# A change to a kernel

A Trainium2 kernel in raw Bass for eight cores. Each change is traced through the code before it is run; then its result is given, and at the end why.

## The inputs

From the reference program:

~~~python
D_MODEL = 1024
BATCH = 8
SEQ = 4096
DEPTH = 2
N_A = DEPTH // 2
N_B = DEPTH - N_A
CONV_WIDTH = 3
N_HEADS = 16
HEAD_DIM = D_MODEL // N_HEADS
D_FF = -(-8 * D_MODEL // (3 * 256)) * 256
Q_BLOCK = 128
N_MOD = 6
LN_EPS = 1e-5
DEEPNORM_ALPHA = (2.0 * DEPTH) ** 0.25
DEEPNORM_BETA = (8.0 * DEPTH) ** -0.25
def setup_inputs(seed: int = 0) -> dict:
    key = jax.random.key(seed)
    ks = jax.random.split(key, 24)
    D, F, H = D_MODEL, D_FF, N_HEADS
    nrm = lambda k, shape, scale: jax.random.normal(k, shape, jnp.float32) * scale
    return {
        "x": nrm(ks[0], (BATCH, SEQ, D), 1.0),
        "c": nrm(ks[1], (BATCH, D), 1.0),
        "w_ada": nrm(ks[2], (DEPTH, D, N_MOD * D), 0.5 * D ** -0.5),
        "b_ada": nrm(ks[3], (DEPTH, N_MOD * D), 0.02),
        "conv_w_in": nrm(ks[4], (N_A, D, 3 * D), D ** -0.5),
        "conv_w": nrm(ks[5], (N_A, CONV_WIDTH, D), CONV_WIDTH ** -0.5),
        "conv_w_out": nrm(ks[6], (N_A, D, D), DEEPNORM_BETA * D ** -0.5),
        "w_ada_kv": nrm(ks[7], (D, 2 * D), 0.5 * D ** -0.5),
        "b_ada_kv": nrm(ks[8], (2 * D,), 0.02),
        "w_k": nrm(ks[9], (D, D), D ** -0.5),
        "w_v": nrm(ks[10], (D, D), DEEPNORM_BETA * D ** -0.5),
        "w_f": nrm(ks[11], (D, H), D ** -0.5),
        "b_f": jax.random.uniform(ks[12], (H,), jnp.float32, 1.0, 5.0),
        "attn_w_q": nrm(ks[13], (N_B, D, D), D ** -0.5),
        "attn_w_o": nrm(ks[14], (N_B, D, D), DEEPNORM_BETA * D ** -0.5),
        "ffn_w_gate": nrm(ks[15], (DEPTH, D, F), D ** -0.5),
        "ffn_w_up": nrm(ks[16], (DEPTH, D, F), D ** -0.5),
        "ffn_w_down": nrm(ks[17], (DEPTH, F, D), DEEPNORM_BETA * F ** -0.5),
        "ln1_g": 1.0 + nrm(ks[18], (DEPTH, D), 0.02),
        "ln1_b": nrm(ks[19], (DEPTH, D), 0.02),
        "ln2_g": 1.0 + nrm(ks[20], (DEPTH, D), 0.02),
        "ln2_b": nrm(ks[21], (DEPTH, D), 0.02),
    }
~~~

## The kernel

This version passes the check below. Parts that the changes do not touch are left out, as marked.

~~~python
import numpy as np
import concourse.bass as bass
import concourse.mybir as mybir
from concourse.bass_utils import run_bass_kernel_spmd
F32 = mybir.dt.float32
BF16 = mybir.dt.bfloat16
AF = mybir.ActivationFunctionType
ALU = mybir.AluOpType
D = 1024
S = 4096
NH = 16
DFF = 2816
NFC = DFF // 128
TT = 512
NT = S // TT
KC = D // 128
# ... lines 17 to 20 left out
def weave(front, back, start, clock):
    for i, _ in enumerate(front):
        clock[0] = i
        if i >= start:
            next(back, None)
# ... lines 26 to 32 left out
def build():
    nc = bass.Bass("TRN2", target_bir_lowering=False)
    pe, act, dve, pool, sp = nc.tensor, nc.scalar, nc.vector, nc.gpsimd, nc.sync
# ... lines 36 to 40 left out
    x = din("x", [S, D])
    cT = din("cT", [128, 8])
    w_ada = din("w_ada", [2, D, 6 * D])
    b_all = din("b_all", [128, 112])
    w_ada_kv = din("w_ada_kv", [D, 2 * D])
    conv_w_in = din("conv_w_in", [D, 3 * D])
    convw = din("convw", [128, 24])
    conv_w_out = din("conv_w_out", [D, D])
    w_k = din("w_k", [D, D])
    w_v = din("w_v", [D, D])
    w_f = din("w_f", [D, NH])
    b_f = din("b_f", [NH, 1])
    w_q = din("w_q", [D, D])
    w_o = din("w_o", [D, D])
    w_gate = din("w_gate", [2, D, DFF])
    w_up = din("w_up", [2, D, DFF])
    w_down = din("w_down", [2, DFF, D])
# ... lines 58 to 60 left out
    out = nc.dram_tensor("out", [S, D], F32, kind="ExternalOutput").ap()
    AXS = [nc.dram_tensor("axs%d" % i, [NT, 128, KC * TT], F32).ap() for i in range(3)]
    HS = [nc.dram_tensor("hs%d" % i, [NT, 128, KC * TT], BF16).ap() for i in range(2)]
    HQd = nc.dram_tensor("hqd", [NT, 128, KC * TT], BF16).ap()
    KSd = nc.dram_tensor("ksd", [NH, 68, S], BF16).ap()
    VSd = nc.dram_tensor("vsd", [NH, 128, S // 128, 128], BF16).ap()
# ... lines 67 to 78 left out
    nbf = A("nbf", [NH, 1], F32)
    epsc = A("epsc", [128, 1], F32)
    onec = A("onec", [128, 1], F32)
    Wf = A("Wf", [128, KC, NH], BF16)
    pv = A("pv", [128, NV * 8], F32)
    carry = A("carry", [128, KC, 2], F32)
    CAR = A("CAR", [NH, 1], F32)
    arena0 = (nc.sbuf_base + 31) // 32 * 32
    def at(name, kb, shape, dt):
        return nc.alloc_sbuf_tensor_at(name, shape, dt, offset=arena0 + int(kb * 1024))
# ... lines 89 to 96 left out
    def flat(t):
        return t[:, :, :].rearrange("p a b -> p (a b)")
# ... lines 99 to 108 left out
    def load_w(key, dst, src):
        i = len(weight_no)
        if i >= 8:
            pool.wait_ge(wt_in[i % 8], 16 * (i // 8))
        pool.dma_start(out=dst, in_=src).then_inc(wt_in[i % 8], 16)
        weight_no[key] = i
# ... lines 115 to 117 left out
    def load_mat(key, dst, src):
        for q in range(4):
            load_w((key, q), dst[:, :, q * 256:(q + 1) * 256],
# ... lines 121 to 127 left out
    def rbank(key):
        return banks[place[key] % 6]
# ... lines 130 to 151 left out
    c_a_out = [sem("c_aout%d" % i) for i in range(3)]
    c_h_out = sem("c_hout")
# ... lines 154 to 165 left out
        sp.dma_start(out=KB0[h % 3][:, :], in_=KSd[h, :, 0:TT]).then_inc(k0_in[h % 3], 16)
        sp.dma_start(out=VB0[h % 3][:, :, :], in_=VSd[h, :, 0:TT // 128, :]).then_inc(v0_in[h % 3], 16)
    Wq = at("Wq", 28, [128, KC, D], BF16)
    Wo = at("Wo", 144, [128, KC, D], BF16)
    def stage_conv():
# ... lines 171 to 174 left out
        XT = at("XT", 92, [128, 4, D], F32)
# ... lines 176 to 181 left out
        AXs = [at("AX%d" % i, (162, 178, 146)[i], [128, KC, TT], F32) for i in range(3)]
# ... lines 183 to 191 left out
        xT = sem("xT")
# ... lines 193 to 239 left out
        def load_x(t):
            if t > 0:
                sp.wait_ge(xT, 8 * t)
            sp.dma_start(out=XT[:, :, :], in_=x[t * TT:(t + 1) * TT, :].rearrange("(s p) d -> p s d", p=128)
                         ).then_inc(x_in, 16)
        def store(t):
            sp.wait_ge(lno, 8 * t + 8)
            sp.dma_start(out=AXS[0][t], in_=flat(AXs[t % 3])).then_inc(c_a_out[t % 3], 16)
            sp.dma_start(out=HS[0][t], in_=flat(H2)).then_inc(c_h_out, 16)
        def sp_prog():
            for o, i in ((ident, ident_in), (lnvt, lnv), (cvw, convw), (cin, cT), (nbf, b_f), (bT, b_all)):
                sp.dma_start(out=o[:, :], in_=i).then_inc(c_in, 16)
            load_x(0)
            for i in range(16):
                load_ada(i)
            load_x(1)
            wait_w(sp, ("Win", 3, 0))
            for i in range(16, 28):
                load_ada(i)
            load_x(2)
            for i in range(28, NADA):
                load_ada(i)
            for t in range(2, NT):
                store(t - 2)
                if t + 1 < NT:
                    load_x(t + 1)
        def pool_prog():
            pool.dma_start(out=maskb[:, :], in_=mask_in[:, 0:128]).then_inc(m_in, 16)
            pool.dma_start(out=Wf[:, :, :], in_=w_f.rearrange("(kc p) n -> p kc n", p=128)).then_inc(wf_in, 16)
            pool.wait_ge(ada_acc, 11)
            for mm in range(4):
                for part in PARTS:
                    load_w(("Win", mm, part), Win[:, mm, part, :, :],
                           conv_w_in[:, part * D + mm * 256:part * D + (mm + 1) * 256].rearrange(
                               "(kc p) n -> p kc n", p=128))
            for mm in range(4):
                load_w(("Wout", mm), Wout[:, mm, :, :],
                       conv_w_out[:, mm * 256:(mm + 1) * 256].rearrange("(kc p) n -> p kc n", p=128))
            pool.wait_ge(ada_ev, 6)
            for n in range(7):
                load_gate_up(0, n)
# ... lines 281 to 296 stand in the diff
                pe.wait_ge(x_in, 16 * (t + 1))
            pe_wait_bank(("cx", t, ch))
            for s_ in range(4):
                ins = pe.transpose(rbank(("cx", t, ch))[:, s_ * 128:(s_ + 1) * 128],
                                   XT[:, s_, ch * 128:(ch + 1) * 128], ident[:, :])
            ins.then_inc(xT, 1)
        def pe_ada(v):
            pe.wait_ge(ada_acc, 8 * v + 8)
            if v > 0:
                pe.wait_ge(ada_ev, v)
            if v == 5:
                pe.wait_ge(lnr, 1)
            for j in range(8):
                ins = pe.matmul(banks[7][:, v * 8 + j:v * 8 + j + 1], acc[v % 2][:, j * 128:(j + 1) * 128], onec[:, :],
                                start=True, stop=True)
            ins.then_inc(ada_sum, 1)
        def pe_mean(t):
            pe.wait_ge(rb_r, 8 * t + 8)
            if t > 0:
                pe.wait_ge(cen, 8 * t)
            for m in range(KC):
                ins = pe.matmul(banks[6][:, :], onesb[:, :], RB[:, m, :], start=(m == 0), stop=(m == KC - 1))
            ins.then_inc(mean_s, 1)
        def pe_var(t):
            pe.wait_ge(sq_s, 8 * t + 8)
            if t > 0:
                pe.wait_ge(lnr, 2 * t)
            if t < 2:
                pe.wait_ge(ada_ev, 5 + t)
            for m in range(KC):
                ins = pe.matmul(banks[7][:, :], onesb[:, :], RB[:, m, :], start=(m == 0), stop=(m == KC - 1))
            ins.then_inc(var_s, 1)
        def pe_prog():
# ... lines 330 to 335 left out
            for t in range(NT):
                pe.wait_ge(h_s, 8 * t + 8)
                for m in range(KC):
                    for part in PARTS:
# ... lines 340 to 343 left out
                        for kc in range(KC):
                            ins = pe.matmul(rbank(key)[:, :], Win[:, m // 2, part, kc, (m % 2) * 128:(m % 2) * 128 + 128],
# ... lines 346 to 356 left out
                for m in range(KC):
# ... lines 358 to 362 left out
                    for kc in range(KC):
                        ins = pe.matmul(rbank(("co", t, m))[:, :], Wout[:, m // 2, kc, (m % 2) * 128:(m % 2) * 128 + 128],
# ... lines 365 to 377 left out
        def act_transposed(t, ch):
            ax = AXs[t % 3]
            if ch == 0 and t >= 3:
                act.wait_ge(c_a_out[t % 3], 16 * (t // 3))
            act.wait_ge(xT, 8 * t + ch + 1)
            key = ("cx", t, ch)
            if t > 0:
                act.activation(out=H[:, ch, :], in_=rbank(key)[:, :], func=AF.Identity,
                               scale=pvec(0)[:, ch:ch + 1], bias=mvec(0, 0)[:, ch:ch + 1]).then_inc(h_s, 1)
            act.activation(out=ax[:, ch, :], in_=rbank(key)[:, :], func=AF.Copy, scale=ALPHA).then_inc(xT_used, 1)
        def act_rstd(t):
# ... lines 389 to 391 left out
            act.activation(out=RS[:, :], in_=banks[7][:, :], func=AF.Ln, scale=1.0 / D,
# ... lines 393 to 395 left out
        def act_square(t, m):
            act.wait_ge(cen, 8 * t + m + 1)
            act.activation(out=RB[:, m, :], in_=AXs[t % 3][:, m, :], func=AF.Square).then_inc(sq_s, 1)
        def act_affine(t, m):
            ax = AXs[t % 3]
            hA, hB, aG, aB = pvec(3), pvec(4), pvec(1), pvec(2)
            act.wait_ge(nrm, 8 * t + m + 1)
            if m == 0 and t > 0:
                act.wait_ge(c_h_out, 16 * t)
# ... lines 405 to 408 left out
        def act_prog():
# ... lines 410 to 414 left out
            for t in range(NT):
                for m in range(KC):
# ... lines 417 to 420 left out
                    act.activation(out=VSb[n % 2][:, :], in_=rbank(("ci", t, m, 2))[:, :],
# ... lines 422 to 434 left out
                for m in range(KC):
                    act.wait_ge(y_used, 8 * t + m + 1)
                    act.activation(out=RB[:, m, :], in_=AXs[t % 3][:, m, :], func=AF.Copy).then_inc(rb_r, 1)
# ... lines 438 to 469 left out
        def dve_chain(t, m):
# ... lines 471 to 475 left out
            dve.tensor_tensor(out=u[:, 2:TT + 2], in0=rbank(("ci", t, m, 1))[:, :], in1=VSb[n % 2][:, :],
# ... lines 477 to 491 left out
            dve.tensor_tensor(out=Z[:, m, :], in0=rbank(("ci", t, m, 0))[:, :], in1=cv[:, :],
                              op=ALU.mult).then_inc(z_done, 1)
        def dve_center(t, m):
            ax = AXs[t % 3]
            if m == 0:
                dve.wait_ge(mean_s, t + 1)
            dve.scalar_tensor_tensor(out=ax[:, m, :], in0=banks[6][:, :], scalar=-1.0 / D, in1=ax[:, m, :],
                                     op0=ALU.mult, op1=ALU.add).then_inc(cen, 1)
        def dve_norm(t, m):
            ax = AXs[t % 3]
# ... lines 502 to 504 left out
        def dve_prog():
# ... lines 506 to 526 left out
            for ch in range(KC):
                dve.wait_ge(xT_used, ch + 1)
                dve.tensor_scalar(out=H[:, ch, :], in0=AXs[0][:, ch, :], scalar1=pvec(15)[:, ch:ch + 1],
                                  scalar2=mvec(0, 0)[:, ch:ch + 1], op0=ALU.mult, op1=ALU.add).then_inc(h_s, 1)
            dve.wait_ge(ini_s, 4)
            for t in range(NT):
# ... lines 533 to 552 left out
                    dve.wait_ge(ada_ev, 5)
                    pv_second_norm(0)
                    dve.wait_ge(pv_s, npv[0])
                if t == 2:
                    dve_ada_out(5)
                for m in range(KC):
                    dve.wait_ge(yc, 8 * t + m + 1)
                    dve.scalar_tensor_tensor(out=AXs[t % 3][:, m, :], in0=rbank(("co", t, m))[:, :],
                                             scalar=g1[:, m:m + 1], in1=AXs[t % 3][:, m, :],
                                             op0=ALU.mult, op1=ALU.add).then_inc(y_used, 1)
                    if t > 0 and m > 0:
                        dve_norm(t - 1, m - 1)
                        if m == KC - 1:
                            dve_norm(t - 1, m)
        def dve_tail():
            yield
            for m in range(0, KC, 2):
                dve_center(NT - 1, m)
                dve_center(NT - 1, m + 1)
                yield
            for _ in range(3):
                yield
            for m in range(0, KC, 2):
                dve_norm(NT - 1, m)
                dve_norm(NT - 1, m + 1)
                yield
        def sp_next():
            sp.wait_ge(bcv, 24 * NT)
            sp.wait_ge(xT, 8 * NT)
            sp.wait_ge(c_h_out, 16)
# ... lines 583 to 588 stand in the diff
            sp.wait_ge(c_h_out, 16 * NT)
            yield
        pool_prog()
        sp_prog()
        pe_prog()
        act_prog()
# ... lines 595 to 607 stand in the diff
        if name not in ffn_sems:
            ffn_sems[name] = sem("f_" + name)
        return ffn_sems[name]
    def stage_ffn(l, ax_in, h_in, ax_dst, gvec, aG, aB, final, before):
# ... lines 612 to 618 stand in the diff
        RS = at(q + "RS", (194, 200)[l], [128, TT], F32)
        SQ = at(q + "SQ", (196, 202)[l], [128, TT], F32)
        OS = [at(q + "OS%d" % i, 192 + 2 * i, [128, 512], F32) for i in range(2)] if final else []
        OL = [at("OL%d" % i, 2 * i, [128, 512], F32) for i in range(8)] if final else []
        def o_buf(t, n):
            return OL[n] if t == NT - 1 else OS[n % 2]
        macc = [at("macc%d" % i, 190 + 2 * i, [128, 512], F32) for i in range(2)] if not final else []
        mring = [at("mring%d" % i, 198 + 2 * i, [128, 512], F32) for i in range(3)] if not final else []
        h_ld = [fsem("h_ld%d" % i) for i in range(2)]
        a_ld = fsem("a_ld")
        gate_s = fsem("gate")
        up_s = fsem("up")
        sl_s = fsem("silu")
        g_s = fsem("g")
        yc = fsem("yc")
        y_used = fsem("y_used")
        acc_s = fsem("acc")
        sq_s = fsem("sq")
        mean_s = fsem("mean")
        cen = fsem("cen")
        var_s = fsem("var")
        lnr = fsem("lnr")
        nrm = fsem("nrm")
        lno = fsem("lno")
        a_out = fsem("aout")
        oT = fsem("oT")
        os_act = fsem("os_act")
        os_dve = fsem("os_dve")
        o_out = [fsem("oout%d" % i) for i in range(2)]
        ring_in = [fsem("ring_in%d" % i) for i in range(3)]
# ... lines 649 to 651 left out
        NPIECE = 0 if final else 128
# ... lines 653 to 662 left out
        def half_at(t, f):
            s = NFC * (t - 1) + f - 9
            return s // 8 if t >= 1 and s >= 0 and s % 8 == 0 and s < NPIECE else -1
        while final and len(rot) % 6:
            take(("none",))
        freed["none"] = lambda: None
        for t in range(NT):
            for f in range(NFC):
# ... lines 671 to 674 left out
                if final and t > 0 and f >= 19:
                    take(("fo", t - 1, 2 * (f - 19)))
                    take(("fo", t - 1, 2 * (f - 19) + 1))
            if final and t > 0:
                take(("fo", t - 1, 6))
                take(("fo", t - 1, 7))
            for m in range(KC):
                take(("fd", l, t, m))
        if final:
# ... lines 684 to 690 left out
        freed["fg"] = lambda l_, t, f: pe.wait_ge(sl_s, NFC * (NT * l_ + t) + f + 1)
        freed["fu"] = lambda l_, t, f: pe.wait_ge(g_s, NFC * (NT * l_ + t) + f + 1)
        freed["fd"] = lambda l_, t, m: pe.wait_ge(y_used, KC * (NT * l_ + t) + m + 1)
        if not final:
            freed["fa"] = lambda h: pe.wait_ge(half_ev, h + 1)
        else:
            freed["fo"] = free_fo
        def pe_front(t):
            h = Hs[t % 2]
            pe.wait_ge(h_ld[t % 2], 16 * ((T0 + t) // 2 + 1))
            for f in range(NFC):
                for k in range(2):
                    key = (("fg", "fu")[k], l, t, f)
                    if t == 0 and f % 2 == 0:
                        wait_w(pe, ("gu", l, f + k))
                    if t == 0 and final and f == 2 and k == 0:
                        pe.wait_ge(ot_s, NT * NH)
                    pe_wait_bank(key)
                    for kc in range(KC):
                        ins = pe.matmul(rbank(key)[:, :], W1[l][:, f // 2 * 2 + k, kc, (f % 2) * 128:(f % 2) * 128 + 128],
                                        h[:, kc, :], start=(kc == 0), stop=(kc == KC - 1))
                    ins.then_inc((gate_s, up_s)[k], 1)
                hf = half_at(t, f)
                if hf >= 0:
                    pe_wait_bank(("fa", hf))
                    pe.wait_ge(ring_acc, 8 * hf + 8)
                    for j in range(4):
                        ins = pe.matmul(rbank(("fa", hf))[:, j:j + 1], macc[hf % 2][:, j * 128:(j + 1) * 128], onec[:, :],
                                        start=True, stop=True)
                    ins.then_inc(half_sum, 1)
                yield
        def pe_down(t):
            for m in range(KC):
                pe_wait_bank(("fd", l, t, m))
                for f in range(NFC):
                    if m == 0 and f in (0, NFC - 2, NFC - 1):
# ... lines 727 to 733 stand in the diff
            h = Hs[t % 2]
            yield
            pe.wait_ge(acc_s, A0[t] + 10)
            if t > 0:
                pe.wait_ge(cen, 8 * (T0 + t))
            pe.matmul(banks[6][:, :], onesb[:, :], h[:, 0, :], start=True, stop=False)
            pe.matmul(banks[6][:, :], onesb[:, :], h[:, 1, :], start=False, stop=True).then_inc(mean_s, 1)
            yield
            for _ in range(KC + 1):
                yield
            if t > 0:
                pe.wait_ge(lnr, 2 * (T0 + t))
            if t < NT - 1:
                pe.wait_ge(acc_s, A0[t] + 28)
                pe.matmul(banks[7][:, :], onesb[:, :], h[:, 2, :], start=True, stop=False)
                pe.matmul(banks[7][:, :], onesb[:, :], h[:, 3, :], start=False, stop=True).then_inc(var_s, 1)
            else:
                for m in range(KC):
                    pe.wait_ge(sq_s, KC * l + m + 1)
                    ins = pe.matmul(banks[7][:, :], onesb[:, :], h[:, m, :], start=(m == 0), stop=(m == KC - 1))
                ins.then_inc(var_s, 1)
            yield
            for _ in range(6):
                yield
            if final:
                for n in range(8):
                    s_, half = n // 2, n % 2
                    if n < 2:
                        pe.wait_ge(lno, 8 * (T0 + t) + 4 + 4 * half)
                    pe_wait_bank(("fo", t, n))
                    for k in range(4):
                        ins = pe.transpose(rbank(("fo", t, n))[:, k * 128:(k + 1) * 128],
                                           AX[:, half * 4 + k, s_ * 128:(s_ + 1) * 128], ident[:, :])
# ... lines 767 to 769 left out
        def act_front(t):
            for f in range(NFC):
                n = NFC * (T0 + t) + f
# ... lines 773 to 775 left out
                act.activation(out=SL[n % 2][:, :], in_=rbank(("fg", l, t, f))[:, :], func=AF.Silu).then_inc(sl_s, 1)
                yield
        def act_back(t):
            yield
            yield
            for m in range(KC):
                if t == NT - 1:
                    act.wait_ge(cen, 8 * (T0 + t) + m + 1)
                    act.activation(out=Hs[t % 2][:, m, :], in_=AX[:, m, :], func=AF.Square).then_inc(sq_s, 1)
# ... lines 785 to 789 left out
            act.activation(out=RS[:, :], in_=banks[7][:, :], func=AF.Ln, scale=1.0 / D,
# ... lines 791 to 795 left out
            for m in range(KC):
                act.wait_ge(nrm, 8 * (T0 + t) + m + 1)
                act.activation(out=AX[:, m, :], in_=AX[:, m, :], func=AF.Identity,
# ... lines 799 to 803 left out
            if final:
                for n in range(0, 8, 2):
# ... lines 806 to 809 left out
                    act.activation(out=o_buf(t, n)[:, :], in_=rbank(("fo", t, n))[:, :], func=AF.Copy).then_inc(os_act, 1)
# ... lines 811 to 824 left out
        def dve_front(t):
            for f in range(NFC):
                n = NFC * (T0 + t) + f
                if final and t == 0 and f == 8:
# ... lines 829 to 833 left out
                dve.tensor_tensor(out=Gt[:, f, :], in0=rbank(("fu", l, t, f))[:, :], in1=SL[n % 2][:, :],
                                  op=ALU.mult).then_inc(g_s, 1)
                if t >= 1 and NFC * (t - 1) + f < NPIECE:
                    dve_piece(NFC * (t - 1) + f)
                hf = half_at(t, f)
                if hf >= 0:
                    c0 = half_cols(hf)
                    dve.wait_ge(half_sum, hf + 1)
                    dve.tensor_tensor(out=modT[:, c0:c0 + 4], in0=rbank(("fa", hf))[:, 0:4], in1=bT[:, c0:c0 + 4],
                                      op=ALU.add).then_inc(half_ev, 1)
                if not final and t == NT - 1 and f == 0:
# ... lines 845 to 857 left out
        def dve_down(t):
            a0 = A0[t]
            dve.wait_ge(a_ld, 16 * (T0 + t + 1))
            for m in range(KC):
                dve.wait_ge(yc, 8 * (T0 + t) + m + 1)
                dve.scalar_tensor_tensor(out=AX[:, m, :], in0=rbank(("fd", l, t, m))[:, :], scalar=gvec[:, m:m + 1],
                                         in1=AX[:, m, :], op0=ALU.mult, op1=ALU.add).then_inc(y_used, 1)
                if m > 0:
# ... lines 866 to 868 left out
                    dve.tensor_tensor(out=RS[:, :], in0=AX[:, 0, :] if m == 1 else RS[:, :], in1=AX[:, m, :],
                                      op=ALU.add).then_inc(acc_s, 1)
            dve_two_terms(RS, Hs[t % 2], 0, a0 + 7)
        def dve_back(t):
# ... lines 873 to 876 left out
            for m in range(KC):
                dve.scalar_tensor_tensor(out=AX[:, m, :], in0=banks[6][:, :], scalar=-1.0 / D, in1=AX[:, m, :],
# ... lines 879 to 885 left out
                dve.tensor_tensor(out=RS[:, :] if m == 0 else SQ[:, :], in0=AX[:, m, :], in1=AX[:, m, :],
# ... lines 887 to 896 left out
            for m in range(KC):
                dve.tensor_tensor(out=AX[:, m, :], in0=AX[:, m, :], in1=RS[:, :], op=ALU.mult).then_inc(nrm, 1)
# ... lines 899 to 902 left out
            if final:
                for n in range(1, 8, 2):
                    i = 8 * t + n
                    dve.wait_ge(oT, i + 1)
                    if i >= 2 and t < NT - 1:
                        dve.wait_ge(o_out[1], 16 * (i // 2))
                    dve.tensor_copy(out=o_buf(t, n)[:, :], in_=rbank(("fo", t, n))[:, :]).then_inc(os_dve, 1)
                    yield
        def load_h(t):
            if t >= 2:
                sp.wait_ge(var_s, T0 + t - 1)
            sp.dma_start(out=flat(Hs[t % 2]), in_=h_in[t]).then_inc(h_ld[t % 2], 16)
        def store(t):
            sp.wait_ge(lno, 8 * (T0 + t) + 8)
            sp.dma_start(out=ax_dst[t], in_=flat(AX)).then_inc(a_out, 16)
        def pool_prog():
            if not final:
                for p in range(NPIECE):
                    if p >= 3:
                        pool.wait_ge(ring_acc, p - 2)
                    pool.dma_start(out=mring[p % 3][:, :], in_=half_src(p)).then_inc(ring_in[p % 3], 16)
            else:
                for t in range(NT):
                    for n in range(8):
                        s_, half = n // 2, n % 2
                        r0 = t * TT + s_ * 128
                        pool.wait_ge((os_act, os_dve)[half], 4 * t + n // 2 + 1)
                        pool.dma_start(out=out[r0:r0 + 128, half * 512:(half + 1) * 512],
                                       in_=o_buf(t, n)[:, :]).then_inc(o_out[half], 16)
                pool.wait_ge(o_out[0], 16 * 4 * NT)
                pool.wait_ge(o_out[1], 16 * 4 * NT)
        def sp_prog():
# ... lines 935 to 946 stand in the diff
                if not final:
                    store(t - 1)
                    sp.wait_ge(a_out, 16 * t)
                else:
                    sp.wait_ge(oT, 8 * t)
                sp.dma_start(out=flat(AX), in_=ax_in[t]).then_inc(a_ld, 16)
        pool_prog()
        sp_prog()
        for t in range(NT):
            weave(pe_front(t), pe_back(t - 1) if t > 0 else before[0](), 1, now)
            pe_down(t)
        for t in range(NT):
            weave(act_front(t), act_back(t - 1) if t > 0 else before[1](), 1, now)
        for t in range(NT):
            weave(dve_front(t), dve_back(t - 1) if t > 0 else before[2](), 1, now)
            dve_down(t)
        if final:
            for back in (pe_back, act_back, dve_back):
                for _ in back(NT - 1):
                    pass
            return None
        def sp_next():
            sp.wait_ge(up_s, NFC * NT)
            sp.wait_ge(a_out, 16 * 2)
            yield
            sp.wait_ge(yc, KC * NT)
            yield
            store(NT - 1)
            sp.wait_ge(a_out, 16 * NT)
            yield
        return (lambda: pe_back(NT - 1)), (lambda: act_back(NT - 1)), (lambda: dve_back(NT - 1)), sp_next, up_s, yc
# ... lines 978 to 992 stand in the diff
        hk_act = sem("hk_act")
        hk_dve = sem("hk_dve")
        hq_act = sem("hq_act")
        hq_dve = sem("hq_dve")
        hq_out = [sem("hq_out%d" % i) for i in range(2)]
        f_s = sem("k_f")
        lf_s = sem("k_lf")
        nf_s = sem("k_nf")
        fb_s = sem("k_fb")
        fb_out = sem("k_fbout")
        k_s = sem("k_k")
        kev_act = sem("k_kev_act")
        kev_dve = sem("k_kev_dve")
        k_out = [sem("k_kout%d" % i) for i in range(2)]
        v_s = sem("k_v")
        vev_act = sem("k_vev_act")
        vev_dve = sem("k_vev_dve")
        v_out = [sem("k_vout%d" % i) for i in range(3)]
        one_s = sem("k_one")
        init_s = sem("k_init")
        kvA, kvB = pvec(14), kvvec(0)
        qA, qB = pvec(13), mvec(1, 0)
        KS4 = KSd[:, 0:64, :].rearrange("(pr a) d t -> a d pr t", a=2)
        VS4 = VSd.rearrange("h p j c -> p h j c")
        for c in range(NT):
            take(("kf", c))
            for pr in range(KC):
                take(("kk", c, pr))
            for n in range(8):
                take(("kv", c, n))
# ... lines 1023 to 1031 left out
        def pe_tile(c):
            HKV = HKVs[c % 2]
# ... lines 1034 to 1038 left out
            for kc in range(KC):
                ins = pe.matmul(rbank(("kf", c))[0:NH, :], Wf[:, kc, :], HKV[:, kc, :], start=(kc == 0), stop=(kc == KC - 1))
            ins.then_inc(f_s, 1)
            yield
            for pr in range(KC):
                if c == 0 and pr % 2 == 0:
                    wait_w(pe, ("Wk", pr // 2))
                pe_wait_bank(("kk", c, pr))
                for kc in range(KC):
                    ins = pe.matmul(rbank(("kk", c, pr))[:, :], Wk[:, kc, pr * 128:(pr + 1) * 128], HKV[:, kc, :],
                                    start=(kc == 0), stop=(kc == KC - 1))
                ins.then_inc(k_s, 1)
                yield
            if c == 0:
                for q in range(4):
                    wait_w(pe, ("Wv", q))
            for n in range(8):
                s_, half = n // 2, n % 2
                pe_wait_bank(("kv", c, n))
                for kc in range(KC):
                    ins = pe.matmul(rbank(("kv", c, n))[:, :], HKV[:, kc, s_ * 128:(s_ + 1) * 128],
                                    Wv[:, kc, half * 512:(half + 1) * 512], start=(kc == 0), stop=(kc == KC - 1))
                ins.then_inc(v_s, 1)
                yield
        def act_hkv(c):
            AX, HKV = AXs[c % 2], HKVs[c % 2]
            act.wait_ge(a_ld[c % 2], 16 * (c // 2 + 1))
            if c >= 2:
                act.wait_ge(v_s, 8 * (c - 1))
            for ch in range(0, KC, 1 if c == 0 else 2):
                act.activation(out=HKV[:, ch, :], in_=AX[:, ch, :], func=AF.Identity,
                               scale=kvA[:, ch:ch + 1], bias=kvB[:, ch:ch + 1]).then_inc(hk_act, 1)
        def act_hq(c):
            if c >= 2:
                act.wait_ge(hq_out[c % 2], 16 * (c // 2))
            for ch in range(0, KC, 2):
# ... lines 1075 to 1082 stand in the diff
            act.activation(out=LF[:, :], in_=rbank(("kf", c))[0:NH, :], func=AF.Exp, scale=-1.0,
                           bias=nbf[:, 0:1]).then_inc(lf_s, 1)
            act.wait_ge(lf_s, 2 * c + 1)
            act.activation(out=LF[:, :], in_=LF[:, :], func=AF.Ln, bias=1.0).then_inc(lf_s, 1)
            act_hq(c)
            yield
            if c >= 2:
                act.wait_ge(k_out[c % 2], 32 * (c // 2))
            for pr in range(0, KC, 2):
                act.wait_ge(k_s, 8 * c + pr + 1)
                act.activation(out=KTs[c % 2][:, pr, :], in_=rbank(("kk", c, pr))[:, :],
# ... lines 1094 to 1099 stand in the diff
                if v < 3:
                    act.wait_ge(one_s, 3)
                else:
                    act.wait_ge(v_out[v % 3], 16 * (v // 3))
                act.activation(out=VST[v % 3][:, 0:8, 0:64],
                               in_=rbank(("kv", c, n))[:, :].rearrange("p (h d) -> p h d", d=64),
                               func=AF.Copy).then_inc(vev_act, 1)
                yield
                yield
        def dve_hkv(c):
            AX, HKV = AXs[c % 2], HKVs[c % 2]
            dve.wait_ge(a_ld[c % 2], 16 * (c // 2 + 1))
            if c >= 2:
                dve.wait_ge(v_s, 8 * (c - 1))
            for ch in range(1, KC, 2):
                dve.tensor_scalar(out=HKV[:, ch, :], in0=AX[:, ch, :], scalar1=kvA[:, ch:ch + 1],
                                  scalar2=kvB[:, ch:ch + 1], op0=ALU.mult, op1=ALU.add).then_inc(hk_dve, 1)
        def dve_hq(c):
            dve.wait_ge(a_ld[c % 2], 16 * (c // 2 + 1))
            if c == 0:
                dve.wait_ge(f_s, 1)
            if c >= 2:
                dve.wait_ge(hq_out[c % 2], 16 * (c // 2))
            for ch in range(1, KC, 2):
                dve.tensor_scalar(out=HQs[c % 2][:, ch, :], in0=AXs[c % 2][:, ch, :], scalar1=qA[:, ch:ch + 1],
                                  scalar2=qB[:, ch:ch + 1], op0=ALU.mult, op1=ALU.add).then_inc(hq_dve, 1)
        def dve_gate(c):
            dve.wait_ge(lf_s, 2 * c + 2)
            dve.wait_ge(init_s, 3 + c)
            if c > 0:
                dve.wait_ge(fb_s, 5 * c)
            dve.tensor_tensor_scan(out=NF[:, :], data0=ONE16[:, :], data1=LF[:, :], initial=CAR[:, 0:1],
                                   op0=ALU.mult, op1=ALU.add).then_inc(nf_s, 1)
            dve.wait_ge(nf_s, c + 1)
            dve.tensor_copy(out=CAR[:, 0:1], in_=NF[:, TT - 1:TT]).then_inc(init_s, 1)
            if c > 0:
                dve.wait_ge(fb_out, 16 * c)
            dve.tensor_copy(out=FB4[:, 1, :], in_=NF[:, :]).then_inc(fb_s, 1)
            dve.wait_ge(fb_s, 5 * c + 1)
            dve.tensor_tensor(out=NR[:, :], in0=NF[:, :], in1=FB4[:, 1, :], op=ALU.subtract).then_inc(fb_s, 1)
            dve.wait_ge(fb_s, 5 * c + 2)
            dve.tensor_copy(out=FB4[:, 2, :], in_=NR[:, :]).then_inc(fb_s, 1)
            dve.wait_ge(fb_s, 5 * c + 3)
            dve.tensor_tensor(out=NR[:, :], in0=NR[:, :], in1=FB4[:, 2, :], op=ALU.subtract).then_inc(fb_s, 1)
            dve.wait_ge(fb_s, 5 * c + 4)
            dve.tensor_copy(out=FB4[:, 3, :], in_=NR[:, :]).then_inc(fb_s, 1)
        def dve_tile(c):
            if c == 0:
# ... lines 1148 to 1155 stand in the diff
            if c >= 2:
                dve.wait_ge(k_out[c % 2], 32 * (c // 2))
            for pr in range(1, KC, 2):
                yield
# ... lines 1160 to 1165 stand in the diff
                v = 4 * c + n // 2
                dve.wait_ge(v_s, 8 * c + n + 1)
                if v < 3:
                    dve.wait_ge(one_s, 3)
                else:
                    dve.wait_ge(v_out[v % 3], 16 * (v // 3))
                dve.tensor_copy(out=VST[v % 3][:, 8:16, 0:64],
                                in_=rbank(("kv", c, n))[:, :].rearrange("p (h d) -> p h d", d=64)).then_inc(vev_dve, 1)
        def pool_prog():
            pool.wait_ge(up_done, NFC * NT)
            load_mat("Wk", Wk, w_k)
            load_mat("Wv", Wv, w_v)
            load_mat("Wq", Wq, w_q)
            pool.wait_ge(down_done, KC * NT)
            for i in range(3):
                pool.memset(VST[i][:, :, 64:128], 1.0).then_inc(one_s, 1)
            load_mat("Wo", Wo, w_o)
            for c in range(NT):
                pool.wait_ge(hq_act, 4 * c + 4)
                pool.wait_ge(hq_dve, 4 * c + 4)
                pool.dma_start(out=HQd[c], in_=flat(HQs[c % 2])).then_inc(hq_out[c % 2], 16)
                pool.wait_ge(fb_s, 5 * c + 5)
                pool.dma_start(out=KSd[:, 64:68, c * TT:(c + 1) * TT], in_=FB4[:, :, :]).then_inc(fb_out, 16)
            for q in range(4):
                wait_w(pool, ("Wq", q))
                wait_w(pool, ("Wo", q))
            pool.wait_ge(fb_out, 16 * NT)
            for i in range(2):
                pool.wait_ge(hq_out[i], 16 * (NT // 2))
        def sp_prog():
            ends = before[3]()
            for c in range(2):
                next(ends)
                sp.dma_start(out=flat(AXs[c]), in_=AXS[1][c]).then_inc(a_ld[c], 16)
            for c in range(NT):
                if c == 2:
                    next(ends)
# ... lines 1203 to 1213 left out
                if c + 2 < NT:
# ... lines 1215 to 1218 left out
                    sp.dma_start(out=flat(AXs[c % 2]), in_=AXS[1][c + 2]).then_inc(a_ld[c % 2], 16)
# ... lines 1220 to 1239 left out
        act_hkv(0)
# ... lines 1241 to 1243 left out
    def stage_attn(v_done, v_stored, f_stored, k_stored, hq_stored, hk_act, hk_dve, vev_act, vev_dve):
        ax_stored = fsem("aout")
        AX = at("AXa", 160, [128, KC, TT], F32)
        HQs = [at("HQ%d" % i, 16 * i, [128, KC, TT], BF16) for i in range(2)]
        QTs = [at("QT%d" % i, (92, 116)[i], [68, NH, TT], BF16) for i in range(2)]
# ... lines 1249 to 1257 left out
        a_ld = sem("a_ald")
# ... lines 1259 to 1283 left out
        for c in range(NT):
            base.append(base[-1] + NH * NG[c])
# ... lines 1286 to 1306 left out
        def at_slot(c, s):
            return base[c] + 1 + s * (NH * NG[c] - 4) // 144
        def at_q(c, k):
            if c == 0:
                return 1 + k * (NH * NG[0] - 4) // 64
            return at_slot(c, k if k < 32 else 72 + k if k < 48 else 80 + k)
        def at_y(c, k):
            if c + 1 == NT:
                return 1 + k // 8 if k < 64 else 9 if k < 72 else 16
            if c + 2 == NT:
                return base[c + 1] + 8 + k * (NH * NG[c + 1] - 80) // 80 + (24 if k >= 72 else 0)
# ... lines 1318 to 1354 left out
        def pe_front(c):
            pe.wait_ge(hq_ld[c % 2], 16 * (c // 2 + 1))
            HQ = HQs[c % 2]
# ... lines 1358 to 1392 left out
        def pe_score(c, h, k, i):
            g = NH * c + h
            if k == 0:
                if c == 0:
                    pe.wait_ge(k0_in[h % 3], 16 * (h // 3 + 1))
                else:
                    pe.wait_ge(k_in[(g - NH) % 3], 16 * ((g - NH) // 3 + 1))
# ... lines 1400 to 1407 left out
            kb = KB[(g - NH) % 3] if c else KB0[h % 3]
# ... lines 1409 to 1414 left out
        def pe_value(c, h, k, i):
            g = NH * c + h
            if k == 0:
                if c == 0:
                    pe.wait_ge(v0_in[h % 3], 16 * (h // 3 + 1))
                else:
                    pe.wait_ge(v_in[(g - NH) % 3], 16 * ((g - NH) // 3 + 1))
# ... lines 1422 to 1424 left out
            o, vb = banks[4 + g % 2], VB[(g - NH) % 3] if c else VB0[h % 3]
# ... lines 1426 to 1439 left out
        def pe_prog():
# ... lines 1441 to 1444 left out
            for i in range(base[NT] + TURN):
# ... lines 1446 to 1452 left out
                next(bg)
            flush(bg)
        def beside(back, front):
            going = []
            while now[0] < base[NT] + TURN or going:
# ... lines 1458 to 1461 left out
                going = [g for g in going if next(g, 1) is None]
# ... lines 1463 to 1478 left out
        def act_back(c):
# ... lines 1480 to 1483 left out
            act.activation(out=RS[:, :], in_=sbank(("var", c, 0))[:, :], func=AF.Ln, scale=1.0 / D,
# ... lines 1485 to 1489 left out
        def act_prog():
            bg = beside(act_back, act_front)
            for i in range(base[NT]):
                now[0] = i
                act_exp(*locate(i), i)
                next(bg)
            flush(bg)
        def dve_head(c, h, i):
            g = NH * c + h
# ... lines 1499 to 1524 left out
        def dve_back(c):
            for m in range(KC):
                yield from until(at_y(c, 8 * m + 7))
                if m == 0:
                    dve.wait_ge(a_ld, 16 * c + 16)
# ... lines 1530 to 1532 left out
                dve.scalar_tensor_tensor(out=AX[:, m, :], in0=sbank(("y", c, m))[:, :], scalar=g1[:, m:m + 1],
                                         in1=AX[:, m, :], op0=ALU.mult, op1=ALU.add).then_inc(y_used, 1)
                dve.wait_ge(y_used, 8 * c + m + 1)
                dve.tensor_copy(out=H4[:, m, :], in_=AX[:, m, :]).then_inc(rb_r, 1)
            for m in range(KC):
                yield from until(at_y(c, 71) + 2 + (m * STEP[c + 1] if c + 1 < NT else m // 2))
                if m == 0:
                    dve.wait_ge(mean_s, c + 1)
                    dve.tensor_scalar(out=MN[:, :], in0=sbank(("mean", c, 0))[:, :], scalar1=-1.0 / D, scalar2=None,
                                      op0=ALU.mult).then_inc(mn_s, 1)
                    dve.wait_ge(mn_s, c + 1)
                dve.tensor_tensor(out=AX[:, m, :], in0=AX[:, m, :], in1=MN[:, :], op=ALU.add).then_inc(cen, 1)
                dve.wait_ge(cen, 16 * c + 2 * m + 1)
                dve.tensor_tensor(out=H4[:, m, :], in0=AX[:, m, :], in1=AX[:, m, :], op=ALU.mult).then_inc(cen, 1)
            hA, hB, aG, aB = pvec(8), pvec(9), pvec(6), pvec(7)
            for m in range(KC):
# ... lines 1549 to 1552 left out
                dve.tensor_tensor(out=AX[:, m, :], in0=AX[:, m, :], in1=RS[:, :], op=ALU.mult).then_inc(nrm, 1)
                dve.wait_ge(nrm, n + 1)
                dve.tensor_scalar(out=H4[:, m, :], in0=AX[:, m, :], scalar1=hA[:, m:m + 1], scalar2=hB[:, m:m + 1],
# ... lines 1556 to 1558 left out
                dve.tensor_scalar(out=AX[:, m, :], in0=AX[:, m, :], scalar1=aG[:, m:m + 1], scalar2=aB[:, m:m + 1],
                                  op0=ALU.mult, op1=ALU.add).then_inc(lno, 1)
        def dve_prog():
# ... lines 1562 to 1564 left out
            for i in range(base[NT] + TURN):
# ... lines 1566 to 1570 left out
                next(bg)
            flush(bg)
        def sp_prog():
# ... lines 1574 to 1576 left out
            for g in (*range(3, 6), *range(NH, NH + 3), *range(6, NH), *range(NH + 3, NT * NH)):
                c, h = g // NH, g % NH
                b = g - 3
                if not NH <= g < NH + 3:
                    sp.wait_ge(pv_s, base[b // NH] + (b % NH + 1) * NG[b // NH])
# ... lines 1582 to 1585 left out
                sp.dma_start(out=KB[(g - NH) % 3][:, 0:n], in_=KSd[h, :, 0:n]).then_inc(k_in[(g - NH) % 3], 16)
                sp.dma_start(out=VB[(g - NH) % 3][:, 0:n // 128, :], in_=VSd[h, :, 0:n // 128, :]).then_inc(v_in[(g - NH) % 3], 16)
        def load_hq(c):
            if c > 1:
                pool.wait_ge(q_s, 8 * (c - 1))
            pool.dma_start(out=flat(HQs[c % 2]), in_=HQd[c]).then_inc(hq_ld[c % 2], 16)
# ... lines 1592 to 1598 left out
        def store(c):
            pool.wait_ge(lno, 8 * c + 8)
            pool.dma_start(out=AXS[2][c], in_=flat(AX)).then_inc(a_out, 16)
            pool.dma_start(out=HS[1][c], in_=flat(H4)).then_inc(h_out, 16)
        def pool_prog():
# ... lines 1604 to 1610 left out
            pool.dma_start(out=flat(AX), in_=AXS[1][0]).then_inc(a_ld, 16)
# ... lines 1612 to 1614 left out
            for c in range(NT):
# ... lines 1616 to 1619 left out
                if c == NT - 1:
# ... lines 1621 to 1624 left out
                    for n in range(4):
                        load_down(1, n)
                if c > 0:
                    store(c - 1)
                    pool.wait_ge(a_out, 16 * c)
                    pool.dma_start(out=flat(AX), in_=AXS[1][c]).then_inc(a_ld, 16)
# ... lines 1631 to 1633 left out
            for n in range(4, 11):
                load_down(1, n)
# ... lines 1636 to 1651 left out
    ends = stage_conv()
    ends = stage_ffn(0, AXS[0], HS[0], AXS[1], mvec(0, 5), pvec(11), pvec(12), False, ends)
    ends = stage_attn(*stage_kv(ends))
    stage_ffn(1, AXS[2], HS[1], None, mvec(1, 5), lvec(2, 1), lvec(3, 1), True, ends)
# ... lines 1656 to 1663 left out
def kernel(x, c, w_ada, b_ada, conv_w_in, conv_w, conv_w_out, w_ada_kv, b_ada_kv,
# ... lines 1665 to 1676 left out
    shared = {
        "w_ada": f(w_ada), "b_all": f(b_all), "w_ada_kv": f(w_ada_kv),
        "conv_w_in": f(conv_w_in)[0], "convw": f(convw), "conv_w_out": f(conv_w_out)[0],
        "w_k": f(w_k), "w_v": f(w_v), "w_f": f(w_f), "b_f": f(b_f).reshape(NH, 1),
# ... lines 1681 to 1692 left out
    return np.stack([np.asarray(r["out"], dtype=np.float32).reshape(S, D) for r in res.results], axis=0)
~~~

## The check

Each version is built for the chip and then run in the instruction-level simulator with its race detector on. The run must end, and the outputs must be finite and agree with the reference within bounds. A version can fail by a data race, a semaphore race, a deadlock, NaN or inf, wrong values, a read of memory that it has not written, or a refusal by the build. The simulator fills memory that was never written with NaN and refuses most reads of bytes that still belong to an earlier tile.

## Change 1, to the kernel above

~~~diff
--- before.py
+++ after.py
@@ -281,16 +281,16 @@
             pool.wait_ge(c_a_out[2], 16 * 2)
             for n in range(4):
                 load_down(0, n)
+            pool.wait_ge(xT, 8 * NT)
+            for n in range(4, 8):
+                load_down(0, n)
             pool.wait_ge(bcv, 24 * NT)
             for n in range(7, 22):
                 if n == 19:
                     pool.wait_ge(yc, 8 * NT)
                 load_gate_up(0, n)
-            for n in range(4, 11):
-                if n == 4:
-                    pool.wait_ge(c_a_out[0], 16 * 3)
-                if n == 8:
-                    pool.wait_ge(c_a_out[1], 16 * 3)
+            pool.wait_ge(c_a_out[1], 16 * 3)
+            for n in range(8, 11):
                 load_down(0, n)
         def pe_transposes(t, ch):
             if ch == 0:
@@ -583,6 +583,9 @@
             sp.wait_ge(c_a_out[0], 16)
             yield
             store(NT - 2)
+            sp.wait_ge(c_a_out[0], 16 * 3)
+            sp.wait_ge(c_h_out, 16 * 2)
+            yield
             store(NT - 1)
             for i, n in enumerate((3, 3, 2)):
                 sp.wait_ge(c_a_out[i], 16 * n)
@@ -595,13 +598,14 @@
         dve_prog()
         return pe_tail, act_tail, dve_tail, sp_next
     W1 = [at("f%d_W1" % l, 0, [128, 22, KC, 256], BF16) for l in range(2)]
-    Wd = [at("f%d_Wd" % l, (146, 92)[l], [128, NFC, D], BF16) for l in range(2)]
+    Wd = [[at("f%d_Wd%d" % (l, i), ((146, 92, 178), (92, 108, 124))[l][i], [128, (8, 8, 6)[i], D], BF16) for i in range(3)]
+          for l in range(2)]
     def load_gate_up(l, n):
         src = (w_gate, w_up)[n % 2][l]
         load_w(("gu", l, n), W1[l][:, n, :, :],
                src[:, (n // 2) * 256:(n // 2) * 256 + 256].rearrange("(kc p) n -> p kc n", p=128))
     def load_down(l, n):
-        load_w(("dn", l, n), Wd[l][:, 2 * n:2 * n + 2, :],
+        load_w(("dn", l, n), Wd[l][n // 4][:, 2 * n % 8:2 * n % 8 + 2, :],
                w_down[l][n * 256:(n + 1) * 256, :].rearrange("(f p) n -> p f n", p=128))
     ffn_sems = {}
     def fsem(name):
@@ -612,7 +616,7 @@
         T0 = NT * l
         A0 = [28 * t + l * (28 * NT - 18) for t in range(NT)]
         q = "f%d_" % l
-        AX = at(q + "AX", (92, 160)[l], [128, KC, TT], F32)
+        AX = at(q + "AX", (162, 160)[l], [128, KC, TT], F32)
         Hs = [at(q + "H%d" % i, ((108, 116), (184, 176))[l][i], [128, KC, TT], BF16) for i in range(2)]
         Gt = at(q + "G", (124, 136)[l], [128, NFC, TT], BF16)
         SL = [at(q + "SL%d" % i, 88 + 2 * i, [128, TT], F32) for i in range(2)]
@@ -727,7 +731,7 @@
                         pe.wait_ge(g_s, NFC * (T0 + t) + (f + 1 if f else NFC - 2))
                     if t == 0 and m == 0 and f % 2 == 0:
                         wait_w(pe, ("dn", l, f // 2))
-                    ins = pe.matmul(rbank(("fd", l, t, m))[:, :], Wd[l][:, f, m * 128:(m + 1) * 128], Gt[:, f, :],
+                    ins = pe.matmul(rbank(("fd", l, t, m))[:, :], Wd[l][f // 8][:, f % 8, m * 128:(m + 1) * 128], Gt[:, f, :],
                                     start=(f == 0), stop=(f == NFC - 1))
                 ins.then_inc(yc, 1)
         def pe_back(t):
@@ -935,12 +939,11 @@
             ends = before[3]()
             next(ends)
             load_h(0)
+            next(ends)
+            sp.dma_start(out=flat(AX), in_=ax_in[0]).then_inc(a_ld, 16)
             if not final:
-                sp.dma_start(out=flat(AX), in_=ax_in[0]).then_inc(a_ld, 16)
-            next(ends)
+                next(ends)
             load_h(1)
-            if final:
-                sp.dma_start(out=flat(AX), in_=ax_in[0]).then_inc(a_ld, 16)
             for t in range(1, NT):
                 if t + 1 < NT:
                     load_h(t + 1)
@@ -978,15 +981,15 @@
     def stage_kv(before):
         Wk = at("Wk", 44, [128, KC, D], BF16)
         Wv = at("Wv", 60, [128, KC, D], BF16)
-        AXs = [at("AXk%d" % i, (0, 160)[i], [128, KC, TT], F32) for i in range(2)]
+        AXs = [at("AXk%d" % i, (0, 92)[i], [128, KC, TT], F32) for i in range(2)]
         HKVs = [at("HKV%d" % i, (16, 76)[i], [128, KC, TT], BF16) for i in range(2)]
-        HQs = [at("HQk%d" % i, (176, 108)[i], [128, KC, TT], BF16) for i in range(2)]
+        HQs = [at("HQk%d" % i, (184, 108)[i], [128, KC, TT], BF16) for i in range(2)]
         KTs = [at("KT%d" % i, (84, 136)[i], [128, KC, TT], BF16) for i in range(2)]
         VST = [at("VST%d" % i, 124 + 4 * i, [128, NH, 128], BF16) for i in range(3)]
         LF = at("LF", 198, [NH, TT], F32)
         NF = at("NF", 200, [NH, TT], F32)
         NR = at("NR", 202, [NH, TT], F32)
-        ONE16 = at("ONE16", 184, [NH, TT], F32)
+        ONE16 = at("ONE16", 192, [NH, TT], F32)
         FB4 = at("FB4", 24, [NH, 4, TT], BF16)
         up_done, down_done = before[4], before[5]
         a_ld = [sem("k_ald%d" % i) for i in range(2)]
@@ -1075,8 +1078,6 @@
                 act.activation(out=HQs[c % 2][:, ch, :], in_=AXs[c % 2][:, ch, :], func=AF.Identity,
                                scale=qA[:, ch:ch + 1], bias=qB[:, ch:ch + 1]).then_inc(hq_act, 1)
         def act_tile(c):
-            if c + 1 < NT:
-                act_hkv(c + 1)
             act.wait_ge(f_s, c + 1)
             if c > 0:
                 act.wait_ge(nf_s, c)
@@ -1094,6 +1095,8 @@
                                func=AF.Copy).then_inc(kev_act, 1)
                 yield
                 yield
+            if c + 1 < NT:
+                act_hkv(c + 1)
             for n in range(0, 8, 2):
                 v = 4 * c + n // 2
                 act.wait_ge(v_s, 8 * c + n + 1)
@@ -1148,8 +1151,6 @@
                 dve.memset(ONE16[:, :], 1.0).then_inc(init_s, 1)
                 dve.memset(CAR[:, :], 0.0).then_inc(init_s, 1)
                 dve.memset(FB4[:, 0, :], -1.0).then_inc(init_s, 1)
-            if c + 1 < NT:
-                dve_hkv(c + 1)
             dve_hq(c)
             yield
             dve_gate(c)
@@ -1160,6 +1161,8 @@
                 yield
                 dve.wait_ge(k_s, 8 * c + pr + 1)
                 dve.tensor_copy(out=KTs[c % 2][:, pr, :], in_=rbank(("kk", c, pr))[:, :]).then_inc(kev_dve, 1)
+            if c + 1 < NT:
+                dve_hkv(c + 1)
             for n in range(1, 8, 2):
                 yield
                 yield
~~~

### Trace

1. Hunks in order.
 - Conv `pool_prog`: `load_down(0, 4..7)` moves ahead of `bcv`, behind `xT >= 64`; pieces 8..10 keep `c_a_out[1] >= 48`; the `c_a_out[0]` wait goes.
 - Conv `sp_next`: one more `yield`, after waits `c_a_out[0] >= 48` and `c_h_out >= 32`.
 - `Wd` becomes three tensors per layer; `load_down` and the `pe_down` operand are re-indexed.
 - `f0_AX` moves from 92 to 162 KiB.
 - FFN `sp_prog`: the AX load follows the second `next(ends)`; layer 0 has a third.
 - KV: `AXk1` 160→92, `HQk0` 176→184, `ONE16` 184→192.
 - `act_hkv(c+1)` and `dve_hkv(c+1)` move behind the K evictions.

2. Index arithmetic. `Wd[l][n // 4][:, 2 * n % 8:2 * n % 8 + 2, :]` parses as `(2*n) % 8`. n=0 gives part 0 rows 0..1, n=5 part 1 rows 2..3, n=10 part 2 rows 4..5 of 6. The reader `Wd[l][f // 8][:, f % 8, ...]` at f=0, 10, 21 takes part 0 row 0, part 1 row 2, part 2 row 5. These match.

3. Layer 0 map. Part 0 takes 16 KiB at 146..162, part 1 92..108, part 2 12 KiB at 178..190. AX is 162..178, H 108..124, Gt 124..146, macc 190..194, RS 194, SQ 196, mring 198..204. Nothing overlaps. Layer 1 parts are 92, 108 and 124..136, the old contiguous range.

4. Does part 1 land on live XT (92..108)? XT is read only by `pe.transpose(... XT[:, s_, ...])`, whose last of each four does `then_inc(xT, 1)`. Eight per tile makes 64 at tile 7, channel 7; the Trainium skill's TensorE page has MATMULs completing in program order, so 64 means every read ended. `XT[:, :, :]` fills the whole 16 KiB, so another conv buffer there could only live after tile 7; some conv allocations are left out, and no printed line shows one.

5. Can the new pool wait block? `xT` 64 needs `load_x(7)`, which SP issues at t=6 after `store(4)`. That depends on no pool load past Wout. `wait_w` goes by key through `weight_no`, so reordering changes only i, and `load_w` waits `16 * (i // 8)` before reusing a semaphore. Each increment remains attributable.

6. Dropped `c_a_out[0]` wait. It guarded 162..178, conv AX0 (tiles 0, 3, 6). The new writer there is SP's f0_AX load. The second `next(ends)` does `store(NT - 2)`, which is tile 6, then waits `c_a_out[0] >= 48`: all three AX0 stores. The store itself waits `lno >= 56`, so every compute write of tile 6 precedes it. Part 2 overlaps AX1 and keeps `c_a_out[1] >= 48`, the store of tile 7.

7. Generator count. Conv `sp_next` yields three times; layer 0 calls `next` three times, the last sending `store(7)` and waiting `c_h_out >= 128` before `load_h(1)`. Layer 1 calls it twice, as before. `c_h_out >= 32` cannot be met by mixed increments: `act_affine` waits `16 * t` before H2 is rewritten, so the H2 stores run one at a time.

8. Is there a cycle between SP and layer 0? `pe_front(0)` needs `h_ld[0]`, issued after the first `next`. The conv tail is woven with that front. AX is first needed at `dve.wait_ge(a_ld, 16)` in `dve_down(0)`, after the front. `lno` 56 needs nothing from `load_h(1)` or the AX load. Pool's wait for `c_a_out[1]` 48 needs `store(7)`, which follows the AX load on SP; that load waits only for AX0. No cycle.

9. AXk1 at 92..108 overwrites Wd part 1. SP loads it after the FFN's second `next`, behind `sp.wait_ge(yc, KC * NT)`: all down matmuls ended. It reads `AXS[1][1]`, covered by `a_out >= 32`. The FFN tail still uses AX at 162..178 and Hs[1] at 116..124, and no printed KV buffer lies on either.

10. HQk0 at 184..192 covers part 2's end and macc0. `act_hq(0)` comes after `act.wait_ge(f_s, 1)`, and `dve_hq(0)` waits `f_s` too. `f_s` comes from a matmul behind every down matmul and macc read on PE. PE took `ring_acc` before each macc read, so DVE's accumulator writes are ordered too.

11. ONE16 at 192..194 is old macc1. Half 15 has s=120, at t=6, f=19 (110+19-9). There DVE does `dve.wait_ge(half_sum, 16)`, long before `dve.memset(ONE16...)`. It ends below RS at 194, which the tail still uses.

12. Attention on the moved ranges. QT0 at 92..108 now lies over AXk1, last read by `hq(7)`. `pe_front(0)` waits `hq_ld[0]`; pool issues that load after the KV pool program's `hq_out[i] >= 64`, which follows `hq_act` and `hq_dve` 32. Hence Q matmuls, and any eviction into QT0, come after those reads. `fb_out >= 128` orders ONE16's last scan likewise.

13. AXa at 160..176 now lies over f0_AX, still being stored for tile 7 early in KV. SP at c=2 does `store(NT - 1)` and waits `a_out` 128 before loading tile 4. `hq(4)` needs that load, and pool waits `hq` 20 and later before reaching AXa's load. Ordered. KB0 and VB0 addresses, and several attention buffers, are left out; the diff does not alter them, so an overlap with 184..194 cannot be excluded on the printed lines, nor does any show one.

14. Moved `hkv(c+1)`. For c=0 it waits `a_ld[1] >= 16`, loaded after `yc`. For c=1 it waits `v_s >= 8`, tile 0's V; for c=6, `v_s >= 48`, tile 5's V. PE needs no HKV(c+1) before `pe_tile(c+1)`. The load of tile c+1 is issued in SP iteration c-1, whose evictions precede `act_tile(c)` and `dve_tile(c)`. At c=3 the load of tile 4 follows the FFN tail's store; the hidden weaving lines carry that tail, and the yield counts of the tile generators are unchanged. Every tile is still converted once, in order, so the `hk_act` and `hk_dve` totals hold. `act_hq(c)` has no `a_ld` wait of its own, but `act_hkv(c)` ran earlier on ACT with that wait.

15. SP order in layer 1: AX at 160 loads after the second `next`, as before, only ahead of `load_h(1)`. The two use different semaphores and disjoint bytes (160..176 against 176..184).

16. Forecast. The riskiest new access is the early f0_AX load over conv AX0, closed by `sp.wait_ge(c_a_out[0], 16 * 3)`; next come pieces 4..7 over XT, closed by `pool.wait_ge(xT, 8 * NT)`. No fault was found. The remaining doubt is the unprinted buffer addresses near 184..194 KiB. A pass is expected.

Verdict before the run: it passes the check (chance of passing: 86 in 100).

### Result

The version passed the check. It also gave the right result on a Trainium2 chip.

## Why change 1 passed

A near version failed with a data race:

~~~text
RaceCondition: Single-core race (core 0)
WRITE(H2_70) without proper synchronization with prior op WRITE(f0_H1_5335) that updates f_h_ld1 to 16, but this WRITE only waited on f_h_ld1 >= 0. The prior op is SDMA packets on HWDGE queue of SP (qSPDynamicHW) engines 0,1,2,3,4,5,6,7,8,9,10,11,12,13,14,15 (#78 on engine 0).
Prior Instruction I-5610 :  SP DMACopy out=[dt.bfloat16@f0_H1_5335_set:[[4096, 128], [1, 4096]]] in=[dt.bfloat16@hs0_set+524288:[[4096, 128], [1, 4096]]] queue=qSPDynamicHW mode=Copy oob_is_err=True cce_op=AluOpType.bypass single_packet=False ant_dge_precooked=True  update:S[f_h_ld1]+=16
[cut]
~~~

From that version to this one:

~~~diff
--- before.py
+++ after.py
@@ -942,7 +942,7 @@
             next(ends)
             sp.dma_start(out=flat(AX), in_=ax_in[0]).then_inc(a_ld, 16)
-            load_h(1)
             if not final:
                 next(ends)
+            load_h(1)
             for t in range(1, NT):
                 if t + 1 < NT:
~~~

The place most easily broken is `load_h(1)` in layer 0. The change adds a `yield` to the conv `sp_next`, so the second `next(ends)` now stops after `store(NT - 2)`, with only `c_a_out[0] >= 48` and `c_h_out >= 32` waited for after it. `store(NT - 1)` is still to come, and nothing on SP has waited for tile 7's norm or its H2 writes. The third `next(ends)`, taken under `if not final:`, resumes there. It issues `store(NT - 1)`, which waits `lno >= 64`, and then meets `sp.wait_ge(c_h_out, 16 * NT)`, 128, before the last yield. `load_h(1)` follows it, so every H2 write and every DMA read of H2 has ended.

The near version calls `load_h(1)` before that third `next`. Its message names the load `f0_H1_5335`, from `hs0_set`, as prior op, and a `WRITE(H2_70)` that waited on `f_h_ld1 >= 0`: the two share bytes and nothing orders them. The H2 allocation is left out; the message shows the overlap. The writer is likely `act_affine` of tile 7, whose printed waits are on `nrm` and `c_h_out`, never on the load. In the kernel before the change, the second `next` already ran through `c_h_out >= 128`, which protected the same load. The rule comes from the code and the message.

The trace in hindsight. The forecast was right. Step 7 decided it: "the last sending `store(7)` and waiting `c_h_out >= 128` before `load_h(1)`" is the order that the near version breaks. It did not say that H2 lies under f0_H1, and step 16 ranked two other accesses as riskiest. No step's conclusion is false; step 8's "that load waits only for AX0" leaves out `c_h_out >= 32`, which makes no cycle either. Steps 4 and 13 rested partly on left-out allocations, and step 14 on left-out SP and weaving lines. The pass settles for the simulator the doubts over 92..108 and 184..194; the chip gave the right result too.

To carry over. When a `yield` is added to a generator that carries one stage's last stores, recount which waits each `next` reaches and check every load placed between two `next` calls against the buffers that the earlier stage still writes.
